# A change to a kernel

A Trainium2 kernel in Tile. Each change is traced through the code before it is run; then its result is given, and at the end why.

## The inputs

From the reference program:

~~~python
D_MODEL = 1024
BATCH = 1
SEQ = 256
DEPTH = 1
HEAD_DIM = 64
SCALE = HEAD_DIM ** -0.5
EPS = 1e-6
NEG = -1e30
DIL_PAIRS = ((128, 1), (512, 4), (2048, 16))
N_DIL_GROUPS = len(DIL_PAIRS)
HEADS_A = 8
WIDTH_A = N_DIL_GROUPS * HEADS_A * HEAD_DIM
OUT_A = HEADS_A * HEAD_DIM
ROT_DIM_A = HEAD_DIM // 4
THETA_PARTIAL = 500000.0
HEADS_B_Q = 8
HEADS_B_KV = 2
WIDTH_B_Q = HEADS_B_Q * HEAD_DIM
WIDTH_B_KV = HEADS_B_KV * HEAD_DIM
OUT_B = WIDTH_B_Q
Q_BLOCK = 128
GRID_W = 64
THETA_AXIAL = 10000.0
N_BRANCHES = 2
IN_COLS = 3 * WIDTH_A + WIDTH_B_Q + 2 * WIDTH_B_KV + N_BRANCHES * D_MODEL
N_EXPERTS = 32
TOP_K = 4
D_FF = 1024
SWIGLU_LIMIT = 7.0
SWIGLU_ALPHA = 1.702
EXPERT_BLOCK = 128
DEPTH_2 = 2
N_MIXERS = 3
GDN_DK = 128
GDN_DV = 128
GDN_HEADS = D_MODEL // GDN_DK
GDN_CONV = 4
GDN_CHUNK = 64
GDN_QK = GDN_HEADS * GDN_DK
GDN_V = GDN_HEADS * GDN_DV
GDN_IN = 2 * GDN_QK + 2 * GDN_V + 2 * GDN_HEADS
MOBA_DH = 128
MOBA_HEADS = D_MODEL // MOBA_DH
MOBA_BLOCK = 256
def setup_inputs(seed=0):
    out = dict(first_inputs(seed))
    for name, value in second_inputs(seed + 1).items():
        if name != "x":
            out[name + "_2"] = value
    return out
def setup_inputs(seed=0):
    import zlib
    import numpy as np
    out = dict(_drawn_inputs(seed))
    spreads = {}
    factors = {'qn_a': 3.053,
     'kn_a': 5.092,
     'qn_b': 3.459,
     'b_gate_up': 4.705,
     'b_down': 5.343,
     'a_norm_g_2': 22.807}
    for name, (base, spread) in spreads.items():
        noise = np.random.default_rng([zlib.crc32(name.encode()), seed]).standard_normal(out[name].shape)
        drawn = base * np.exp(spread * noise) if base else spread * noise
        out[name] = jnp.asarray(drawn.astype(out[name].dtype))
    for name, factor in factors.items():
        out[name] = (out[name] * factor).astype(out[name].dtype)
    return out
~~~

## The kernel

This version passes the check below. Parts that the changes do not touch are left out, as marked.

~~~python
import math
from contextlib import ExitStack
import numpy as np
import concourse.bass as bass
import concourse.tile as tile
from concourse import mybir
from concourse.bass import ds
from concourse._compat import with_exitstack
F32 = mybir.dt.float32
F32R = mybir.dt.float32r
I32 = mybir.dt.int32
U32 = mybir.dt.uint32
AF = mybir.ActivationFunctionType
OP = mybir.AluOpType
AX = mybir.AxisListType
D = 1024
S = 256
# ... lines 18 to 26 stand in the diff
BIAS = 9
TAIL = 5
MANUAL = {mybir.EngineType.PE, mybir.EngineType.DVE, mybir.EngineType.Activation}
ALL = MANUAL | {mybir.EngineType.Activation, mybir.EngineType.Pool}
# ... lines 31 to 36 left out
A = 8
# ... lines 38 to 47 left out
def dense_tiles():
    first, second = [], []
    def cols(plan, w, c0, n=512, nk=8):
# ... lines 51 to 55 left out
    for br, w in enumerate(("w_proj_a", "w_proj_b")):
# ... lines 57 to 80 left out
    return first, second
def bcast(ap, n):
    return bass.AP(tensor=ap.tensor, offset=ap.offset, ap=[[0, n]] + [list(x) for x in ap.ap])
class Ring:
# ... lines 85 to 91 stand in the diff
        v = self._view(place, shape)
        for n, (dst, src) in enumerate(parts):
            self.nc.sync.dma_start(dst(v), src)
            if n in between:
# ... lines 96 to 113 stand in the diff
        return v
    def free(self, i=None):
# ... lines 116 to 145 stand in the diff
        gens = [g for g in gens if next(g, 0) is None]
@with_exitstack
def kernel_body(ctx: ExitStack, tc: tile.TileContext, a, out):
    nc = tc.nc
    P = nc.NUM_PARTITIONS
    cst = ctx.enter_context(tc.tile_pool(name="cst", bufs=1))
    ringp = ctx.enter_context(tc.tile_pool(name="ringp", bufs=1))
    psum = ctx.enter_context(tc.tile_pool(name="psum", bufs=2, space=bass.MemoryType.PSUM))
    def mm_tiles(n=2):
        return [psum.tile([128, 512], F32, name="mm", bufs=4) for _ in range(n)]
    plan = []
    same = lambda v: v
    first, second = dense_tiles()
    def plan_dense(w, tiles):
        at = 0
        for i, parts in enumerate(tiles):
# ... lines 162 to 164 left out
            if w is a["w_first"] and i == 0:
                plan.append(((nk, n), [(lambda v, k=k: v[:, k:k + 2], src[:, k:k + 2]) for k in range(0, nk, 2)]))
            else:
                plan.append(((nk, n), [(same, src)]))
    plan_dense(a["w_first"], first)
    n_block1 = len(plan)
    both = {}
    for e in range(NE + 1):
        if e < NE:
            for k in range(4):
                w = a["w_gate_up"][e, k // 2]
# ... lines 176 to 182 stand in the diff
        f = {NE - 2: 0, NE - 1: NE - 4, NE: NE - 2}.get(e, 0 if e % 2 else e - 2)
        if e and f >= 0 and (f or e == 2):
            w2 = lambda f, n: a["w_down"][f // 2, n][:, f % 2 * TILE:(f % 2 + 1) * TILE].rearrange("p (k c) -> p k c", k=8)
            for n in range(2):
                if n and e == NE:
                    for k0, ks in ((0, (0, 4)), (4, (4, 6, 8))):
                        plan.append(((8, 512), [(lambda v, o=4 * h + k - k0, m=k1 - k: v[:, o:o + m], w2(f + h, 1)[:, k:k1])
                                                for k, k1 in zip(ks, ks[1:]) for h in range(2)]))
                else:
                    both[len(plan)] = a["w_down"][f // 2, n]
                    for h in range(2):
                        plan.append(((8, 512), [(same, w2(f + h, n))]))
    n_moe = len(plan)
    plan_dense(a["w_second"], second)
    def const(name, shape, src, eng=nc.scalar):
        t = cst.tile(shape, F32, name=name)
        eng.dma_start(t, src)
        return t
# ... lines 201 to 214 stand in the diff
    sp1 = b1.enter_context(ExitStack())
# ... lines 216 to 230 stand in the diff
    nc.sync.dma_start(xp[0], a["xp"][:128, :])
# ... lines 232 to 240 stand in the diff
            nc.tensor.matmul(idle[:, :128], x, x, start=True, stop=True)
    def late(pool, shape, name, src):
        t = pool.tile(shape, F32, name=name, bufs=1)
        nc.sync.dma_start(t, src)
        return t
    def rsqrt(dst, src, scale, eps):
        n = dst.shape[-1]
# ... lines 248 to 251 left out
    class Halves:
        def __init__(self, n_tiles, unit, first=0):
# ... lines 254 to 286 left out
    def dense_tok(ps, xh, xl, hv, nk, n, unit, head=1, tail=1, hooks={}, mid=None):
        nu = nk // unit
        cuts = sorted({0, nu} | set(range(min(head, nu), max(nu - tail, 0) + 1)))
        for u0, u1 in zip(cuts, cuts[1:]):
            ws = [hv.get() for _ in range(u0, u1)]
            for t in range(2):
                for k in range(u0 * unit, u1 * unit):
                    wh, wl = ws[k // unit - u0]
                    u = k % unit
                    if mid and t and u1 == nu and u == 0:
                        mid(k // unit - u0)
                    hs = xh[:, k, t * 128:(t + 1) * 128]
                    ls = xl[:, k, t * 128:(t + 1) * 128]
                    o = ps[t][:, :n]
                    nc.tensor.matmul(o, hs, wh[:, u], start=k == 0, stop=False)
                    nc.tensor.matmul(o, hs, wl[:, u], start=False, stop=False)
                    nc.tensor.matmul(o, ls, wh[:, u], start=False, stop=k == nk - 1)
            for u in range(u0, u1):
                if u in hooks:
                    hooks[u]()
    def transposed(dst_fn, src, nd, evac):
        for k in range(0, nd, 2):
            pt = psum.tile([128, 2, 256], F32, name="tp")
# ... lines 310 to 314 left out
    def halves_T(dst_h, dst_l, src, t, n):
        pt = psum.tile([128, 4, 128], F32, name="tp")
        for k in range(4):
            nc.tensor.transpose(pt[:, k], src[:, (4 * n + k) * 128:(4 * n + k + 1) * 128], ident)
        v = lambda x: x[:, 4 * n:4 * n + 4, t * 128:(t + 1) * 128]
        nc.scalar.activation(v(dst_h), pt, AF.Copy)
        yield
        nc.vector.tensor_tensor(v(dst_l), pt, v(f32(dst_h)), op=OP.subtract)
    def drain(gen):
        for _ in gen:
            pass
    hT_h = rt.tile([128, 8, S], F32R)
    hT_l = rt.tile([128, 8, S], F32R)
    start = ctx.enter_context(ExitStack())
    start.enter_context(tc.manual_schedule(engines=ALL))
# ... lines 330 to 344 left out
    hv = Halves(1, 2, 2)
    hv.ahead = -1
# ... lines 347 to 378 left out
    products(0, 3, ("hh", "lh", "hl"))
    for u in (1, 2, 3):
        products(1, u, ("hh", "lh", "hl"))
    start.close()
    start = ctx.enter_context(ExitStack())
    start.enter_context(tc.manual_schedule(engines={mybir.EngineType.Pool}))
    gqk_b = att.tile([128, 2, 64], F32, bufs=1)
    nc.sync.dma_start(gqk_b[:, 0], bcast(a["qn_b"], 128))
    nc.sync.dma_start(gqk_b[:, 1], bcast(a["kn_b"], 128))
    rope_b = late(att, [128, 2, 2, 64], "rope_b", a["c_rope_b"].rearrange("(t p) (c d) -> p t c d", p=128, c=2))
    gqk_a = att.tile([128, 2, 3, 64], F32, bufs=1)
    nc.sync.dma_start(gqk_a[:, 0], bcast(a["qn_a"], 128))
    nc.sync.dma_start(gqk_a[:, 1], bcast(a["kn_a"], 128))
# ... lines 392 to 399 stand in the diff
    start.close()
    def head_factors(sqt, nh):
        s_ = wk.tile([128, 24], F32, name="ss")
        r_ = wk.tile([128, 24], F32, name="rs")
        for t in range(2):
            c = slice(t * nh, (t + 1) * nh)
            nc.vector.tensor_reduce(s_[:, c], sqt[:, t, :nh * 64].rearrange("p (h d) -> p h d", d=64),
                                    axis=AX.X, op=OP.add)
            rsqrt(r_[:, c], s_[:, c], 1.0 / 64, 1e-6)
# ... lines 409 to 433 left out
            pt = psum.tile([128, 2, 256], F32, name="tp")
# ... lines 435 to 465 left out
            pt = psum.tile([128, 2, 256], F32, name="tp")
# ... lines 467 to 473 left out
    def att_a(hp):
        q, k, v = QA[hp], KA[hp], VA[hp]
        Pm, PT = {}, {}
        def scores(h, t):
            sc = psum.tile([128, 512], F32, name="sc")
# ... lines 479 to 493 left out
        def flip(h):
            pt = att.tile([128, 8, 128], F32, name="pt")
            for half in range(2):
                tp = psum.tile([128, 4, 128], F32, name="tp")
# ... lines 498 to 523 left out
        o = psum.tile([128, 256], F32, name="sc")
# ... lines 525 to 528 left out
    def att_b(b):
        Pm, PT = {}, {}
        def scores(x):
            sc = psum.tile([128, 2, 256], F32, name="sc")
# ... lines 533 to 546 left out
        def flip(x):
            tp = psum.tile([128, 2, 256], F32, name="tp")
# ... lines 549 to 558 left out
        o = psum.tile([128, 256], F32, name="sc")
# ... lines 560 to 573 left out
    ps = mm_tiles()
    dense_tok(ps, hT_h, hT_l, Halves(1, 4), 8, 256, 4, hooks={0: rest[H1]})
# ... lines 576 to 580 left out
    hv = Halves(12, 2)
    for hp in range(4):
# ... lines 583 to 585 left out
        for g in range(3):
            ps = mm_tiles()
            dense_tok(ps, hT_h, hT_l, hv, 8, 384, 2, hooks=rest)
# ... lines 589 to 591 left out
            else:
                for t in range(2):
                    nc.scalar.activation(VA[hp][:, t].rearrange("p g c -> p (g c)"), ps[t][:, :384], AF.Copy)
        att_b(hp)
        att_a(hp)
    sp1.close()
    split = sp1.enter_context(tc.tile_pool(name="split1b", bufs=3, reuse_waits="tile"))
    depth = 2
# ... lines 600 to 612 stand in the diff
    def gates(br):
        hv = Halves(2, 2)
        gb = wk.tile([128, D], F32, name="gb", bufs=1)
# ... lines 616 to 622 stand in the diff
                nc.scalar.activation(sig[c][:, t], sig[c][:, t], AF.Sigmoid)
    def branch(br, oh, ol):
# ... lines 625 to 631 stand in the diff
                    nc.vector.tensor_tensor(m, ps[t], g, op=OP.mult)
                else:
                    nc.vector.tensor_tensor(g, ps[t], g, op=OP.mult)
                    nc.vector.tensor_tensor(m, m, g, op=OP.add)
    gates(0)
    branch(0, oA_h, oA_l)
    gates(1)
    branch(1, oB_h, oB_l)
    mT_h, mT_l = hT_h, hT_l
    def evac_m(k, pt):
        for kk in range(2):
            nat = pt[:, kk].rearrange("p (r j i) -> p i j r", r=4, j=4)
            v = lambda t: t[:, k + kk].rearrange("p (i j r) -> p i j r", j=4, r=4)
            nc.scalar.activation(v(mT_h), nat, AF.Copy)
            nc.vector.tensor_tensor(v(mT_l), nat, v(f32(mT_h)), op=OP.subtract)
    transposed(None, merged, 8, evac_m)
# ... lines 648 to 665 stand in the diff
    h2 = rt.tile([128, 2, D], F32, name="hT_h")
    def x1_sum(t, c, y):
        s_ = slice(c * 512, (c + 1) * 512)
        nc.vector.tensor_tensor(acc[:, t, s_], y, xn[t][:, s_], op=OP.add)
        nc.scalar.activation(scratch, acc[:, t, s_], AF.Square, accum_out=ssm[:, t, c:c + 1])
        nc.vector.tensor_tensor(xn[t][:, s_], acc[:, t, s_], g_ffn_row[:, s_], op=OP.mult)
        if c:
            nc.gpsimd.tensor_tensor(ssm[:, t, 0:1], ssm[:, t, 0:1], ssm[:, t, 1:2], op=OP.add)
            rsqrt(rsm[:, t:t + 1], ssm[:, t, 0:1], 1.0 / D, 1e-6)
    def x1_T(t, c):
        pt = psum.tile([128, 4, 128], F32, name="tp")
# ... lines 677 to 695 left out
        for _ in range(n):
            nc.tensor.matmul(idle[:, :128], ident, ident, start=True, stop=True)
    hv = Halves(2, 2)
    ps = mm_tiles()
# ... lines 700 to 705 left out
    ps = mm_tiles()
# ... lines 707 to 711 left out
    rkp = psum.tile([128, 2, NE], F32, name="sc")
    with tc.manual_schedule(engines=ALL):
        dense_tok(ps, mT_h, mT_l, hv, 8, 512, 2, tail=3, mid=first_half)
# ... lines 715 to 723 left out
        nc.tensor.matmul(rkp[:, 0], ltri, sel[:, 0], start=True, stop=True)
        nc.tensor.matmul(rkp[:, 1], ones, sel[:, 0], start=True, stop=False)
        keep_warm(7)
        nc.tensor.matmul(rkp[:, 1], ltri, sel[:, 1], start=False, stop=True)
        keep_warm(4)
# ... lines 729 to 760 stand in the diff
        nc.tensor.matmul(cnt, ones, sel[:, 1], start=False, stop=True)
        cmax = mp.tile([128, 1], F32, bufs=1)
        nc.vector.tensor_reduce(cmax, cnt, axis=AX.X, op=OP.max)
        nc.vector.tensor_copy(cmaxi, cmax)
        g4 = mp.tile([128, 2, 4], F32, bufs=1)
        gsum = mp.tile([128, 4], F32, bufs=1)
        nc.vector.tensor_tensor(g4, mx8[:, :, :4], mx8[:, :, 0:1].to_broadcast([128, 2, 4]), op=OP.subtract)
        nc.scalar.activation(g4, g4, AF.Exp)
        nc.vector.tensor_reduce(gsum[:, :2], g4, axis=AX.X, op=OP.add)
        nc.vector.reciprocal(gsum[:, 2:], gsum[:, :2])
        nc.vector.tensor_tensor(g4, g4, gsum[:, 2:, None].to_broadcast([128, 2, 4]), op=OP.mult)
# ... lines 772 to 806 stand in the diff
            for f in hooks.get(k, ()):
                f()
            xk = x(k)
            for h, w in enumerate(wt(k)):
                for n in range(2):
                    nc.tensor.matmul(ps[n][64 * h:64 * h + 64], xk, w[:, n * 512:(n + 1) * 512],
                                     start=k == 0, stop=k == 7, skip_group_check=True)
        for n in range(2):
            nc.scalar.activation(gu[:, n], ps[n], AF.Copy)
    def activate(act, bias, n):
        tp = psum.tile([128, 4, 128], F32, name="tp")
# ... lines 818 to 828 left out
    def add_rows(n, lhs):
        for t in range(2):
            o = psum.tile([128, 512], F32, name="sc")
            parts = lhs(t)
            for i, (l, r) in enumerate(parts):
                nc.tensor.matmul(o, l, r, start=i == 0, stop=i == len(parts) - 1)
            s_ = acc[:, t, n * 512:(n + 1) * 512]
            nc.vector.tensor_tensor(s_, s_, o, op=OP.add)
    def overflow():
        most = nc.values_load(cmaxi[0:1, 0:1], skip_runtime_bounds_check_because="only compared")
        with tc.If(most > 64):
            with tc.For_i(0, NE // 2, 1) as e2:
                for e1 in range(2):
                    e = e2 * 2 + e1
                    rke = mp.tile([128, 2, 1], F32, name="rke", bufs=1)
                    gme = mp.tile([128, 2, 1], F32, name="gme", bufs=1)
                    be = mp.tile([128, 16], F32, name="be", bufs=1)
                    nc.vector.tensor_copy(rke, rk[:, :, ds(e, 1)])
                    nc.vector.tensor_copy(gme, gm[:, :, ds(e, 1)])
                    nc.vector.tensor_copy(be, bgu[:, ds(e * 16, 16)])
# ... lines 849 to 860 stand in the diff
                                                    .rearrange("a p f -> p (a f)"))
                            return w_
                        def wt(k):
# ... lines 864 to 870 stand in the diff
                        for k in range(8):
                            w_ = weights(*((a["w_down"][ds(e2, 1)], n, e1 * TILE + k * 512) for n in range(2)))
# ... lines 873 to 887 stand in the diff
                            add_rows(n, lambda t: [(gT[:, t], y[:64, n])])
    def from_ring(k):
        w = ring.get() if k % 2 == 0 else ring.tiles[ring.at - 1]
        for h in range(2):
            yield w[:, k % 2, h * 1024:(h + 1) * 1024]
        if k % 2:
# ... lines 894 to 928 stand in the diff
            for k in range(8):
                for f in (hooks0, hooks)[n].get(k, ()):
                    f()
                for h in range(2):
                    nc.tensor.matmul(ps[n][64 * h:64 * h + 64], acts[e + h][:, k], w(h, k),
# ... lines 934 to 1008 stand in the diff
    class Stream:
        def __init__(self):
            self.q, self.cur, self.pos, self.ahead = [], None, 0, AHEAD
            self.n, self.pool = 0, 0
        def _emit(self):
            if self.cur is None:
                if ring.at not in ring.tiles:
                    return False
                self.pos, self.cur = 0, ring.get()
                self.unit = {256: 4, 1024: 1}.get(self.cur.shape[2], 2)
            src = self.cur[:, self.pos:self.pos + self.unit].rearrange("p a b -> p (a b)")
            n = src.shape[1]
# ... lines 1021 to 1039 left out
    hv = Stream()
    def feat_unit(ps, nf, unit, k):
        wh, wl = hv.get()
        for u in range(unit):
            for f in range(nf):
                c = slice(f * 128, (f + 1) * 128)
                o = ps(f)
                first = k + u == 0 and f % 2 == 0
# ... lines 1048 to 1058 left out
        def add(self, t, n, y):
            x = res_t[:, t, n * 512:(n + 1) * 512]
            nc.vector.scalar_tensor_tensor(x, x, ALPHA, y, op0=OP.mult, op1=OP.add)
# ... lines 1062 to 1082 left out
    def boundary(r, tail, ps, head):
        first, rest = [], {}
        def transpose(t, n):
            rest[t, n] = to_xT(t, n)
            next(rest[t, n])
# ... lines 1088 to 1097 left out
        hv.ahead = AHEAD
# ... lines 1099 to 1116 left out
    class OutProj:
        def __init__(self, oh, ol):
            self.oh, self.ol = oh, ol
        def first(self):
# ... lines 1121 to 1139 left out
        def second(self, ln, pool, head, row=None):
# ... lines 1141 to 1157 left out
    def ffn(i, ln, last, head):
        with tc.tile_pool(name="ff1_%d" % i, bufs=1, reuse_waits="tile") as fr, tc.tile_pool(name="ff2_%d" % i, bufs=2, reuse_waits="tile") as fw:
# ... lines 1160 to 1162 left out
            s_ = fw.tile([128, 2, 256], F32, name="silu")
# ... lines 1164 to 1170 left out
            for j in range(1, 11):
# ... lines 1172 to 1175 left out
                s_ = fw.tile([128, 2, 256], F32, name="silu")
# ... lines 1177 to 1198 left out
    def gdn(head):
        with tc.tile_pool(name="gd1", bufs=1, reuse_waits="tile") as gr, tc.tile_pool(name="gd2", bufs=2, reuse_waits="tile") as gw:
# ... lines 1201 to 1278 left out
                gp = psum.tile([128, 3, 8], F32, name="sc")
# ... lines 1280 to 1287 left out
                        rp = psum.tile([128, 4, 128], F32, name="sc")
# ... lines 1289 to 1355 left out
                    tq = psum.tile([128, 2, 2, 128], F32, name="tp")
# ... lines 1357 to 1364 left out
                tpv = psum.tile([128, 2, 2, 128], F32, name="tp")
# ... lines 1366 to 1385 left out
                    kk_ = psum.tile([128, 2, 2, 128], F32, name="sc")
# ... lines 1387 to 1403 left out
                    ps = psum.tile([128, 4, 64], F32, name="sc")
# ... lines 1405 to 1410 left out
                tx = psum.tile([128, 4, 64], F32, name="tp")
# ... lines 1412 to 1425 left out
                    ps = psum.tile([128, 4, 2, 64], F32, name="sc")
# ... lines 1427 to 1441 left out
                pw = psum.tile([128, 4, 128], F32, name="sc")
# ... lines 1443 to 1452 left out
                p0 = psum.tile([128, 2, 128], F32, name="sc")
# ... lines 1454 to 1457 left out
                p1 = psum.tile([128, 2, 128], F32, name="sc")
# ... lines 1459 to 1464 left out
                po = psum.tile([128, 2, 2, 128], F32, name="sc")
# ... lines 1466 to 1511 left out
                    to = psum.tile([128, 2, 256], F32, name="tp")
# ... lines 1513 to 1545 left out
    def moba(head):
        with tc.tile_pool(name="mo1", bufs=1, reuse_waits="tile") as gr, tc.tile_pool(name="mo2", bufs=2, reuse_waits="tile") as gw:
# ... lines 1548 to 1557 left out
            def heads(i, half, first=False):
# ... lines 1559 to 1567 left out
                tmp = gw.tile([128, 2, 4, 32], F32, name="rt")
# ... lines 1569 to 1573 left out
                T[i, half] = gw.tile([128, 4, S], F32, name="qT%d" % i)
                for h in range(0, 4, 2):
                    tp = psum.tile([128, 2, 256], F32, name="tp")
# ... lines 1577 to 1580 left out
            def values(half):
# ... lines 1582 to 1584 left out
                vs[half] = gw.tile([128, 2, 4, 128], F32, name="v")
                for t in range(2):
                    nc.scalar.activation(vs[half][:, t].rearrange("p h d -> p (h d)"), ps[t], AF.Copy)
            def scores(h):
                half, h4 = divmod(h, 4)
                sp = psum.tile([128, 2, 256], F32, name="sc")
# ... lines 1591 to 1609 left out
                tp = psum.tile([128, 3, 128], F32, name="tp")
# ... lines 1611 to 1615 left out
            def apply(h):
                half, h4 = divmod(h, 4)
                v, pt = vs[half], pts[h]
                o = psum.tile([128, 256], F32, name="sc")
                nc.tensor.matmul(o, v[:, 0, h4], pt[:, 0:2].rearrange("p a b -> p (a b)"), start=True, stop=False,
                                 skip_group_check=True)
# ... lines 1622 to 1646 left out
def host_layouts(inputs):
    f = np.float32
    A = {k: np.asarray(v) for k, v in inputs.items()}
    r = {}
    x = A["x"].reshape(S, D)
    r["x"] = x
    perm = np.arange(S).reshape(16, 4, 4).transpose(2, 1, 0).reshape(S)
    r["xp"] = x[perm]
    wi = A["w_in"]
# ... lines 1656 to 1663 stand in the diff
    W["w_proj_b"] = A["w_proj_b"].reshape(2, 4, 64, D).transpose(1, 0, 2, 3).reshape(512, D)
    r["norm_ffn_row"] = A["norm_ffn_g"]
    r["b_router"] = A["b_router"]
    r["b_gate_up"] = A["b_gate_up"].reshape(NE, 16, 128).transpose(2, 0, 1).reshape(128, NE * 16)
    r["c_iota"] = np.arange(64, dtype=f)
    r["c_ltri"] = np.triu(np.ones((128, 128), f), 1)
    r["norm_mix_g"] = A["norm_mix_g"]
    r["norm_ffn_g"] = A["norm_ffn_g"].reshape(8, 128).T
    r["qn_a"], r["kn_a"] = A["qn_a"], A["kn_a"]
    r["qn_b"], r["kn_b"] = A["qn_b"], A["kn_b"]
    r["b_gate"] = A["b_gate"].reshape(-1)
    r["c_ident"] = np.eye(128, dtype=f)
# ... lines 1676 to 1683 left out
    for T in range(2):
        rows = own == T
# ... lines 1686 to 1695 left out
    cc, sc = angles(t % 64, 16, 10000.0)
# ... lines 1697 to 1711 left out
    first, second = dense_tiles()
# ... lines 1713 to 1720 left out
    for l in range(6):
        b = i >> l
        m = (b[:, None] % 2 == 1) & (b[None, :] == b[:, None] - 1)
        lv.append(np.tile(m.T if l == 0 else m, (2, 1)))
    lv.append(np.tile(np.eye(64), (2, 1)))
# ... lines 1726 to 1745 left out
~~~

## The check

Each version is built for the chip and then run in the instruction-level simulator with its race detector on. The run must end, and the outputs must be finite and agree with the reference within bounds. A version can fail by a data race, a semaphore race, a deadlock, NaN or inf, wrong values, a read of memory that it has not written, or a refusal by the build. The simulator fills memory that was never written with NaN and refuses most reads of bytes that still belong to an earlier tile. Tile gives a tile its slot at its first write; tiles of one tag take their slots in the order in which the code first writes them, while other ready work may be reordered; a deadlock over slots is found when the kernel is built.

## Change 1, to the kernel above

~~~diff
--- before.py
+++ after.py
@@ -18,9 +18,9 @@
 NE = 32
 NEG = -1e30
 TILE = 4096
-PAIRS = 5
-APART = 4
-ATEND = 4
+PLACES = 11
+APART = 20
+ATEND = 8
 H1, H2 = 1, 3
 SP1 = 5
 OVER = 16
@@ -85,7 +85,7 @@
     def __init__(self, nc, plan, both, first, end):
         self.nc, self.plan, self.both, self.first, self.end = nc, plan, both, first, end
         self.tiles, self.at, self.next, self.home = {}, 0, 0, {}
-        self.pairs, self.kept = {}, ()
+        self.places, self.kept, self.half = [], (), None
     def _load(self, i, place, between={}):
         shape, parts = self.plan[i]
         self.home[i] = place
@@ -96,18 +96,20 @@
                 between[n]()
         self.tiles[i] = v
     def _view(self, place, shape):
-        return place[:, :int(np.prod(shape))].rearrange("p (a b) -> p a b", a=shape[0])
+        t, n = place
+        return t[:, n * TILE:n * TILE + int(np.prod(shape))].rearrange("p (a b) -> p a b", a=shape[0])
     def load(self, place, between={}):
         while self.next in self.tiles:
             self.next += 1
         if self.next < len(self.plan):
             self._load(self.next, place, between)
-    def ahead(self, i, places):
-        self.x0, self.xi, self.places = i, 0, places
-    def load_ahead(self):
-        if self.xi < len(self.places):
-            self._load(self.x0 + self.xi, self.places[self.xi])
-            self.xi += 1
+    def expert(self):
+        i = self.first + self.xi
+        self._load(i, self.places[self.xi])
+        self.xi += 1
+    def ahead(self):
+        if self.xi < 5:
+            self.expert()
     def get(self):
         v = self.tiles[self.at]
         self.at += 1
@@ -116,30 +118,34 @@
         i = self.at - 1 if i is None else i
         self.tiles[i] = None
         if self.first <= i < self.end:
-            self._refill(*divmod(i - self.first, 2))
+            self._refill(i, i + len(self.places))
         else:
             self.load(self.home[i])
-    def _refill(self, j, m):
-        old, i = self.first + 2 * j, self.first + 2 * (j + PAIRS)
+    def _refill(self, old, i):
+        place = self.home[old]
+        if old == self.out:
+            self.gone = place
+            return
+        i -= old > self.out
         if i >= self.end:
-            if any(self.home[old + m] is k for k in self.kept):
-                self.load(self.home[old + m])
+            if place in self.kept:
+                self.load(place)
             return
-        k = (j + PAIRS) % PAIRS
-        if callable(self.pairs[k]):
-            if not m:
-                return
-            self.pairs[k] = self.pairs[k]()
-        whole, halves = self.pairs[k]
-        if whole is None or i not in self.both or j < APART or i >= self.end - 2 * ATEND:
-            if m and self.home[old] is not halves[0]:
-                self._load(i, halves[0])
-            self._load(i + m, halves[m])
-        elif m:
-            self.nc.sync.dma_start(whole, self.both[i])
+        k = i - self.first
+        if k % 2 and self.half is not None:
+            t, n = self.half
+            self.half = None
+            self.nc.sync.dma_start(t[:, n * TILE:(n + 2) * TILE], self.both[i - 1])
             for h in range(2):
-                self.home[i + h] = halves[h]
-                self.tiles[i + h] = self._view(halves[h], self.plan[i + h][0])
+                self.home[i - 1 + h] = t, n + h
+                self.tiles[i - 1 + h] = self._view((t, n + h), self.plan[i - 1 + h][0])
+            return
+        beside = self.places[(self.places.index(place) + 1) % len(self.places)]
+        if (k % 2 == 0 and beside[0] is place[0] and beside[1] == place[1] + 1 and i in self.both
+                and APART <= k and i < self.end - ATEND):
+            self.half = place
+            return
+        self._load(i, place)
 def lockstep(*gens):
     gens = list(gens)
     while gens:
@@ -176,7 +182,7 @@
                 if k % 2 == 0:
                     both[len(plan)] = w
                 src = w[:, k % 2 * TILE:(k % 2 + 1) * TILE].rearrange("p (k c) -> p k c", k=2)
-                if len(plan) == n_block1 + 2 * PAIRS:
+                if len(plan) == n_block1 + PLACES:
                     plan.append(((2, 2048), [(lambda v, i=i: v[:, i:i + 1], src[:, i:i + 1]) for i in range(2)]))
                 else:
                     plan.append(((2, 2048), [(same, src)]))
@@ -201,14 +207,13 @@
     rt = ctx.enter_context(tc.tile_pool(name="resT", bufs=1, reuse_waits="tile"))
     rs1 = ctx.enter_context(ExitStack())
     res = rs1.enter_context(tc.tile_pool(name="res1", bufs=1))
-    ringx = rs1.enter_context(tc.tile_pool(name="ringx", bufs=1, reuse_waits="tile"))
     ring = Ring(nc, plan, both, n_block1, n_moe)
     def places(pool, n):
         t = pool.tile([128, n * TILE], F32, name="ring%d" % n)
-        return t, [t[:, i * TILE:(i + 1) * TILE] for i in range(n)]
-    kept, kept2 = places(ringp, 2)
-    _, (lone,) = places(ringx, 1)
-    ring.kept = kept2
+        return [(t, i) for i in range(n)]
+    three = places(ringp, 3)
+    ring.kept = three[:2]
+    ring.out = n_moe - 14
     right = ctx.enter_context(ExitStack())
     b1 = ctx.enter_context(ExitStack())
     wk = b1.enter_context(tc.tile_pool(name="wk1", bufs=2))
@@ -216,15 +221,14 @@
     split = sp1.enter_context(tc.tile_pool(name="split1", bufs=SP1))
     depth = SP1 - 1
     att = right.enter_context(tc.tile_pool(name="att", bufs=2, side="right"))
-    oA = res.tile([128, 2, 4, S], F32R, name="oA")
+    oA_h, oA_l = [res.tile([128, 4, S], F32R, name=n) for n in ("oA_h", "oA_l")]
     oB = res.tile([128, 2, 4, S], F32R, name="oB")
-    oA_h, oA_l, oB_h, oB_l = oA[:, 0], oA[:, 1], oB[:, 0], oB[:, 1]
+    oB_h, oB_l = oB[:, 0], oB[:, 1]
     mhalf = cst.tile([128, 32], F32)
     nc.gpsimd.memset(mhalf, -0.5)
-    one = cst.tile([1, 128], F32)
-    nc.gpsimd.memset(one, 1.0)
     ones = cst.tile([128, 128], F32)
     nc.gpsimd.memset(ones, 1.0)
+    one = ones[:1]
     xp = [att.tile([128, D], F32, name="pt") for t in range(2)]
     g_row = wk.tile([128, D], F32, name="tmp4")
     nc.scalar.dma_start(g_row[:1], a["norm_mix_g"][None, :])
@@ -232,9 +236,9 @@
     ident = const("ident", [128, 128], a["c_ident"])
     warm = cst.tile([128, 1], F32)
     nc.scalar.activation(warm, mhalf[:, 0:1], AF.Exp)
-    ring.load(kept2[1], {0: lambda: nc.sync.dma_start(xp[1], a["xp"][128:, :])})
-    ring.load(lone)
-    ring.load(kept2[0])
+    ring.load(three[2], {0: lambda: nc.sync.dma_start(xp[1], a["xp"][128:, :])})
+    ring.load(three[0])
+    ring.load(three[1])
     def stay_warm(n, x):
         idle = psum.tile([128, 512], F32, name="mm", bufs=4)
         for _ in range(n):
@@ -392,8 +396,6 @@
     rope_a = late(att, [128, 2, 2, 16], "rope_a", a["c_rope_a"].rearrange("(t p) (c d) -> p t c d", p=128, c=2))
     maskA = late(att, [128, 2, 512], "maskA", a["c_mask_a"].rearrange("(t p) k -> p t k", p=128))
     iota64 = const("iota64", [128, 64], bcast(a["c_iota"], 128), nc.sync)
-    ltri = const("ltri", [128, 128], a["c_ltri"], nc.sync)
-    b_router = const("b_router", [128, NE], bcast(a["b_router"], 128), nc.sync)
     g_ffn = const("g_ffn", [128, 8], a["norm_ffn_g"], nc.sync)
     wr = late(wk, [128, 8, NE], "wr", a["w_router"].rearrange("(k p) e -> p k e", p=128))
     nc.gpsimd.tensor_tensor(wr, wr, g_ffn[:, :, None].to_broadcast([128, 8, NE]), op=OP.mult)
@@ -600,13 +602,8 @@
     right.close()
     b2 = right
     extra = b2.enter_context(tc.tile_pool(name="extra", bufs=1, side="right", reuse_waits="tile"))
-    four, four4 = places(extra, 4)
-    _, (fifth,) = places(extra, 1)
-    ring.ahead(n_block1, four4 + [fifth])
-    for k in range(2):
-        ring.pairs[k] = four[:, 2 * k * TILE:2 * (k + 1) * TILE], four4[2 * k:2 * k + 2]
-    ring.pairs[2] = None, [fifth, lone]
-    ring.pairs[3] = kept, kept2
+    ring.places = places(extra, 5) + three
+    ring.xi = 0
     acc = cst.tile([128, 2, D], F32)
     merged = acc
     sig = {}
@@ -616,7 +613,7 @@
         tc.keep_in_program_order(nc.gpsimd.dma_start(gb, bcast(a["b_gate"][br * D:(br + 1) * D], 128)))
         for c in range(2):
             ps = mm_tiles()
-            dense_tok(ps, hT_h, hT_l, hv, 8, 512, 2, hooks={1: ring.load_ahead})
+            dense_tok(ps, hT_h, hT_l, hv, 8, 512, 2, hooks={1: ring.ahead})
             sig[c] = wk.tile([128, 2, 512], F32, name="tmp4")
             for t in range(2):
                 nc.vector.tensor_tensor(sig[c][:, t], ps[t], gb[:, c * 512:(c + 1) * 512], op=OP.add)
@@ -625,7 +622,7 @@
         hv = Halves(1, 2)
         for c in range(2):
             ps = mm_tiles()
-            dense_tok(ps, oh, ol, hv, 4, 512, 2, hooks={0: ring.load_ahead} if br + c == 0 else {})
+            dense_tok(ps, oh, ol, hv, 4, 512, 2, hooks={0: ring.ahead} if br + c == 0 else {})
             for t in range(2):
                 m, g = merged[:, t, c * 512:(c + 1) * 512], sig[c][:, t]
                 if br == 0:
@@ -648,18 +645,20 @@
     xn = [wk.tile([128, D], F32, name="tmp4") for t in range(2)]
     for t in range(2):
         nc.sync.dma_start(xn[t], a["x"][t * 128:(t + 1) * 128, :])
-    x1T = res.tile([128, 2, 4, S], F32, name="oA")
-    x1T = [x1T[:, c] for c in range(2)]
+    x1T = [res.tile([128, 4, S], F32, name=n) for n in ("oA_h", "oA_l")]
     rows_ = res.tile([128, 2, D], F32, name="oB")
-    g_ffn_row, scratch = rows_[:, 0], rows_[:, 1, :512]
+    g_ffn_row, scratch, spare = rows_[:, 0], rows_[:, 1, :512], rows_[:, 1, 768:]
+    ltri, b_router = rows_[:, 1, 512:640], rows_[:, 1, 640:640 + NE]
+    lg = rows_[:, 1, 704:768].rearrange("p (t e) -> p t e", t=2)
+    nc.gpsimd.dma_start(ltri, a["c_ltri"])
+    nc.gpsimd.dma_start(b_router, bcast(a["b_router"], 128))
     nc.gpsimd.dma_start(g_ffn_row, bcast(a["norm_ffn_row"], 128))
     ssm = cst.tile([128, 2, 2], F32)
     rsm = cst.tile([128, 2], F32)
-    lg = cst.tile([128, 2, NE], F32)
     mx8 = cst.tile([128, 2, 8], F32)
     ix8 = cst.tile([128, 2, 8], U32)
     ixf = cst.tile([128, 2, 8], F32)
-    oh = cst.tile([128, 2, 4, NE], F32)
+    oh = spare.rearrange("p (t j e) -> p t j e", t=2, j=4)
     sel = cst.tile([128, 2, NE], F32)
     rk = cst.tile([128, 2, NE], F32)
     lps = [psum.tile([128, NE], F32, name="sc") for t in range(2)]
@@ -729,32 +728,30 @@
         nc.vector.scalar_tensor_tensor(rk, rkp, 1.0, sel, op0=OP.add, op1=OP.mult)
         nc.vector.tensor_scalar(rk, rk, -1.0, None, op0=OP.add)
     sp1.close()
-    more = [ExitStack(), ExitStack()]
-    def one_more(i):
-        pool = more[i].enter_context(tc.tile_pool(name="extra%d" % (2 + i), bufs=1, side="right", reuse_waits="tile"))
-        _, (p,) = places(pool, 1)
-        ring.load(p)
-    def side_by_side():
-        more[1].close()
-        more[0].close()
-        pool = b2.enter_context(tc.tile_pool(name="extra4", bufs=1, side="right", reuse_waits="tile"))
-        return places(pool, 2)
-    one_more(0)
+    def more(name, n):
+        pool = b2.enter_context(tc.tile_pool(name=name, bufs=1, side="right", reuse_waits="tile"))
+        for p in places(pool, n):
+            ring.places.append(p)
+            ring.xi = len(ring.places) - 1
+            ring.expert()
+    more("extra2", 1)
     b1.close()
-    one_more(1)
-    ring.pairs[4] = side_by_side
+    more("extra3", 2)
     mp = b2.enter_context(tc.tile_pool(name="mp", bufs=2, reuse_waits="tile"))
     gm = mp.tile([128, 2, NE], F32, bufs=1)
     cmaxi = mp.tile([128, 1], I32, bufs=1)
-    bgu = mp.tile([128, NE * 16], F32, bufs=1)
+    low = rt.tile([128, 2 * D], F32, name="hT_l")
+    xe = low[:, :D].rearrange("p (k c) -> p k c", k=8)
+    psel2 = low[:, D:D + 256].rearrange("p (t j c) -> p t j c", t=2, j=2)
+    gmT = low[:, D + 256:D + 512]
+    bgu = low[:, D + 512:]
     nc.gpsimd.dma_start(bgu, a["b_gate_up"])
-    bias = res.tile([128, 2, D], F32, name="oA")
-    b_down, gmT = bias[:NE, 0], bias[:NE, 1, :256]
-    nc.gpsimd.dma_start(b_down, a["b_down"])
-    xe = rt.tile([128, 8, 256], F32, name="hT_l")
-    gs = res.tile([128, 2, D], F32, name="oB")
-    gu = gs[:, 0].rearrange("p (n c) -> p n c", n=2)
-    small = gs[:, 1].rearrange("p (i j c) -> p i j c", i=4, j=4)
+    high = res.tile([128, D], F32, name="oA_l")
+    def act_of(e):
+        t, n = (high, 0) if e < NE - 2 else ring.gone
+        return t[:, n * TILE + 512 * (e % 2):n * TILE + 512 * (e % 2 + 1)].rearrange("p (k c) -> p k c", k=8)
+    gu = rows_[:, 0].rearrange("p (n c) -> p n c", n=2)
+    small = rows_[:, 1, :768].rearrange("p (i j c) -> p i j c", i=3, j=4)
     def gates_of_experts():
         cnt = psum.tile([128, NE], F32, name="sc")
         nc.tensor.matmul(cnt, ones, sel[:, 0], start=True, stop=False)
@@ -772,35 +769,35 @@
         for t in range(2):
             nc.vector.tensor_tensor(oh[:, t], oh[:, t], g4[:, t, :, None].to_broadcast([128, 4, NE]), op=OP.mult)
         nc.vector.tensor_reduce(gm, oh.rearrange("p t j e -> p t e j"), axis=AX.X, op=OP.add)
+        nc.gpsimd.dma_start(spare, a["b_down"])
     def down_bias():
+        g4 = gu[:, 0, :256].rearrange("p (t q e) -> p t q e", t=2, q=4)
+        nc.vector.tensor_copy(g4, gm[:, :, None, :].to_broadcast([128, 2, 4, NE]))
         tp = psum.tile([128, 2, 128], F32, name="tp")
         for t in range(2):
-            nc.tensor.transpose(tp[:NE, t], gm[:, t], ident)
-        nc.vector.tensor_copy(gmT, tp[:NE].rearrange("p a b -> p (a b)"))
+            nc.tensor.transpose(tp[:, t], gu[:, 0, t * 128:(t + 1) * 128], ident)
+        nc.vector.tensor_copy(gmT, tp.rearrange("p a b -> p (a b)"))
         for t in range(2):
-            for n in range(2):
-                o = psum.tile([128, 512], F32, name="sc")
-                nc.tensor.matmul(o, gmT[:, t * 128:(t + 1) * 128], b_down[:, n * 512:(n + 1) * 512],
-                                 start=True, stop=True)
-                s_ = acc[:, t, n * 512:(n + 1) * 512]
+            for q in range(4):
+                p = slice(32 * q, 32 * (q + 1))
+                o = psum.tile([128, 256], F32, name="sc")
+                nc.tensor.matmul(o, gmT[p, t * 128:(t + 1) * 128], spare[p], start=True, stop=True)
+                s_ = acc[:, t, q * 256:(q + 1) * 256]
                 nc.vector.tensor_tensor(s_, s_, o, op=OP.add)
-    def gather(rks, n, xe):
-        ps = mp.tile([128, 2, n, 64], F32, name="psel%d" % n, bufs=1)
-        for j in range(0, n, 2):
-            m = min(2, n)
-            for t in range(2):
-                nc.vector.tensor_tensor(ps[:, t, j:j + m], iota64[:, None, :].to_broadcast([128, m, 64]),
-                                        rks(t)[:, j:j + m, None].to_broadcast([128, m, 64]), op=OP.is_equal)
-        def chunk(k, j=0, m=n):
-            tp = psum.tile([128, 2, 256], F32, name="tp")
-            w = m * 64
+    def gather(rks, n, ps, xe):
+        for t in range(2):
+            nc.vector.tensor_tensor(ps[:, t], iota64[:, None, :].to_broadcast([128, n, 64]),
+                                    rks(t)[:, :, None].to_broadcast([128, n, 64]), op=OP.is_equal)
+        def chunk(k):
+            w = n * 64
+            tp = psum.tile([128, 2, w], F32, name="tp")
             for kk in range(2):
                 c = slice((k + kk) * 128, (k + kk + 1) * 128)
                 for t in range(2):
-                    r = ps[:, t, j:j + m].rearrange("p a b -> p (a b)")
-                    nc.tensor.matmul(tp[:, kk, :w], h2[:, t, c], r, start=t == 0, stop=t == 1)
-            nc.scalar.activation(xe[:, k:k + 2, j * 64:j * 64 + w], tp[:, :, :w], AF.Copy)
-        return ps, chunk
+                    r = ps[:, t].rearrange("p a b -> p (a b)")
+                    nc.tensor.matmul(tp[:, kk], h2[:, t, c], r, start=t == 0, stop=t == 1)
+            nc.scalar.activation(xe[:, k:k + 2], tp, AF.Copy)
+        return chunk
     def gate_up(x, wt, hooks={}):
         ps = mm_tiles()
         for k in range(8):
@@ -849,12 +846,13 @@
                     for w in range(1, 4):
                         rkw = mp.tile([128, 2, 1], F32, name="rkw", bufs=1)
                         nc.vector.tensor_scalar(rkw, rke, -64.0 * w, None, op0=OP.add)
-                        xo = mp.tile([128, 8, 64], F32, name="y2", bufs=1)
-                        _, chunk = gather(lambda t: rkw[:, t], 1, xo)
+                        yo = res.tile([128, D], F32, name="oA_h")
+                        xo = yo[:, :512].rearrange("p (k c) -> p k c", k=8)
+                        chunk = gather(lambda t: rkw[:, t], 1, spare[:, 128:].rearrange("p (t j c) -> p t j c", t=2, j=1), xo)
                         for k in range(0, 8, 2):
                             chunk(k)
                         def weights(*parts):
-                            w_ = gs[:, 0]
+                            w_ = rows_[:, 0]
                             n = 1024 // len(parts)
                             for i, (w, j, c) in enumerate(parts):
                                 nc.gpsimd.dma_start(w_[:, i * n:(i + 1) * n], w[:, j, :, c:c + n]
@@ -864,7 +862,7 @@
                             for h in range(2):
                                 yield weights((a["w_gate_up"][ds(e, 1)], k // 4, k % 4 * 2048 + h * 1024))
                         gate_up(lambda k: xo[:, k], wt)
-                        act = mp.tile([128, 8, 64], F32, name="y2", bufs=1)
+                        act = yo[:, 512:].rearrange("p (k c) -> p k c", k=8)
                         for n in range(2):
                             activate(act, be, n)
                         ps = mm_tiles()
@@ -873,15 +871,15 @@
                             for n in range(2):
                                 nc.tensor.matmul(ps[n][:64], act[:, k], w_[:, n * 512:(n + 1) * 512],
                                                  start=k == 0, stop=k == 7, skip_group_check=True)
-                        y = mp.tile([128, 2, 512], F32, name="y2", bufs=1)
+                        y = yo.rearrange("p (n c) -> p n c", n=2)
                         for n in range(2):
                             nc.scalar.activation(y[:64, n], ps[n][:64], AF.Copy)
-                        g = small[:, 3].rearrange("p a b -> p (a b)").rearrange("p (t c) -> p t c", t=2)
+                        g = spare[:, :128].rearrange("p (t c) -> p t c", t=2)
                         tp = psum.tile([128, 2, 128], F32, name="tp")
                         for t in range(2):
-                            nc.vector.tensor_scalar(g[:, t, :64], iota64, rkw[:, t], gme[:, t],
+                            nc.vector.tensor_scalar(g[:, t], iota64, rkw[:, t], gme[:, t],
                                                     op0=OP.is_equal, op1=OP.mult)
-                            nc.tensor.transpose(tp[:64, t], g[:, t, :64], ident)
+                            nc.tensor.transpose(tp[:64, t], g[:, t], ident)
                         gT = gu[:64, 0, :256].rearrange("p (t c) -> p t c", t=2)
                         nc.vector.tensor_copy(gT, tp[:64])
                         for n in range(2):
@@ -894,35 +892,32 @@
             ring.free()
     acts, group, pair = {}, {}, {}
     def select(e):
-        group["ps"], group["chunk"] = gather(lambda t: rk[:, t, e:e + 4], 4, xe)
-    def turn():
-        ps = group["ps"].rearrange("p t (j h) c -> p t j (h c)", h=2)
-        e = group["e"]
-        pT = mp.tile([128, 2, 2, 128], F32R, name="pT", bufs=1)
-        gc = mp.tile([128, 2], F32, name="gc", bufs=2)
-        tp = psum.tile([128, 2, 2, 128], F32, name="tp")
-        gp = psum.tile([128, 2, 2], F32, name="sc")
-        for j in range(2):
-            for t in range(2):
-                nc.tensor.transpose(tp[:, j, t], ps[:, t, j], ident)
-            for t in range(2):
-                nc.tensor.matmul(gp[:, j], ps[:, t, j], gm[:, t, e + 2 * j:e + 2 * j + 2], start=t == 0, stop=t == 1)
+        group["chunk"] = gather(lambda t: rk[:, t, e:e + 2], 2, psel2, xe)
+    def turn(e):
+        ps = psel2.rearrange("p t h c -> p t (h c)")
+        gc = mp.tile([128, 1], F32, name="gc", bufs=2)
+        pT = mp.tile([128, 2, 128], F32R, name="pT", bufs=1)
+        tp = psum.tile([128, 2, 128], F32, name="tp")
+        gp = psum.tile([128, 2], F32, name="sc")
+        for t in range(2):
+            nc.tensor.transpose(tp[:, t], ps[:, t], ident)
+        for t in range(2):
+            nc.tensor.matmul(gp, ps[:, t], gm[:, t, e:e + 2], start=t == 0, stop=t == 1)
         nc.scalar.activation(pT, tp, AF.Copy)
         for h in range(2):
-            nc.vector.tensor_copy(gc[64 * h:64 * h + 64], gp[64 * h:64 * h + 64, :, h])
-        group["pT"], group["gc"] = pT, gc
-    def rows(j, n):
-        y = mp.tile([128, 2, 512], F32R, name="y2", bufs=1)
-        gc = group["gc"][:, j:j + 1]
+            nc.vector.tensor_copy(gc[64 * h:64 * h + 64], gp[64 * h:64 * h + 64, h:h + 1])
+        group["gc"], group["pT"] = gc, pT
+    def rows(n):
+        y = res.tile([128, 2, 512], F32R, name="oA_h")
+        gc = group["gc"]
         nc.scalar.activation(y[:, 0], pair["ps"][n], AF.Copy, scale=gc)
         nc.vector.scalar_tensor_tensor(y[:, 1], pair["ps"][n], gc, f32(y[:, 0]), op0=OP.mult, op1=OP.subtract)
         pair["y"] = y
-    def combine(j, n):
+    def combine(n):
         y, pT = pair["y"], group["pT"]
-        add_rows(n, lambda t: [(pT[:, j, t], y[:, 0]), (pT[:, j, t], y[:, 1])])
+        add_rows(n, lambda t: [(pT[:, t], y[:, 0]), (pT[:, t], y[:, 1])])
     def down(e, hooks={}, hooks0={}):
         ps = pair["ps"] = mm_tiles()
-        j = e // 2 % 2
         for n in range(2):
             w2 = [ring.get(), ring.get()]
             w = lambda h, k: w2[k // 4][:, 4 * h + k % 4] if n and e == NE - 2 else w2[h][:, k]
@@ -934,75 +929,69 @@
                                      start=k == 0, stop=k == 7, skip_group_check=True)
             ring.free(ring.at - 2)
             ring.free(ring.at - 1)
-            rows(j, n)
+            rows(n)
     def half_of(e, n):
         def go():
             if n == 0:
-                acts[e] = (mp.tile([128, 8, 64], F32, name="act") if e < NE - 2 else
-                           bias[:, e % 2, 256:768].rearrange("p (k c) -> p k c", k=8))
+                acts[e] = act_of(e)
             activate(acts[e], bgu[:, e * 16:(e + 1) * 16], n)
         return go
     order_ = ExitStack()
     order_.enter_context(tc.manual_schedule(engines=ALL))
     select(0)
-    group["e"] = 0
     for k in (0, 2):
-        group["chunk"](k, 0, 2)
+        group["chunk"](k)
     for e in range(NE):
         hooks = {k: [] for k in range(8)}
         add = lambda k, f, *args: hooks[k].append(lambda: f(*args))
+        chunk = lambda k: group["chunk"](k)
         if e == 0:
-            add(1, group["chunk"], 4, 0, 2)
-            add(3, group["chunk"], 6, 0, 2)
+            add(1, chunk, 4)
+            add(3, chunk, 6)
             add(6, gates_of_experts)
-        elif e % 4 == 0:
-            add(1, lambda: group["chunk"](4))
-            add(4, lambda: group["chunk"](6))
-        if e == BIAS:
-            add(4, down_bias)
-        if e == 1:
-            for k in range(0, 8, 2):
-                add(7 if k > 3 else 5, group["chunk"], k, 2, 2)
+        elif e % 2 == 0:
+            add(1, chunk, 2)
+            add(3, chunk, 4)
+            add(5, chunk, 6)
         if e and e != OVER + 1:
             o = 0 if e % 2 and e > 2 else 2
             hooks[o].append(half_of(e - 1, 0))
             hooks[o + 1].append(half_of(e - 1, 1))
             if e % 2 and 2 < e < NE - 1:
-                add(3, combine, (e - 3) // 2 % 2, 1)
-        if e % 4 == 1:
-            add(6, turn)
-        if e % 4 == 3 and e < NE - 1:
-            add(4, select, e + 1)
-            add(5, lambda: group["chunk"](0))
-            add(7, lambda: group["chunk"](2))
-        o = e % 4 * 64
+                add(3, combine, 1)
+        if e == BIAS:
+            add(4, down_bias)
+        if e % 2 and e < NE - 1:
+            add(5, turn, e - 1)
+            add(6, select, e + 1)
+            add(7, chunk, 0)
+        o = e % 2 * 64
         gate_up(lambda k: xe[:, k, o:o + 64], from_ring, hooks)
         if e % 2 == 0 and 0 < e < NE - 2:
-            j = (e - 2) // 2 % 2
-            down(e - 2, {3: [lambda: combine(j, 0)]})
-        if e % 4 == 0:
-            group["e"] = e
+            down(e - 2, {3: [lambda: combine(0)]})
         if e == OVER:
-            combine(j, 1)
+            combine(1)
             for n in range(2):
                 half_of(e, n)()
             order_.close()
             overflow()
             order_.enter_context(tc.manual_schedule(engines=ALL))
-    xT_h = rt.tile([128, 8, S], F32R, name="hT_h")
-    xT_l = rt.tile([128, 8, S], F32R, name="hT_l")
     res_t = acc
+    xT = {}
     def to_xT(t, n):
-        return halves_T(xT_h, xT_l, res_t[:, t], t, n)
+        if not xT:
+            xT["h"], xT["l"] = [rt.tile([128, 8, S], F32R, name="hT_" + x) for x in "hl"]
+        return halves_T(xT["h"], xT["l"], res_t[:, t], t, n)
     def first_columns():
         for t in range(2):
             drain(to_xT(t, 0))
-    down(NE - 4, {3: [lambda: combine(0, 0)]}, {2 + n: [half_of(NE - 1, n)] for n in range(2)})
-    down(NE - 2, {3: [lambda: combine(1, 0)], 6: [first_columns]}, {3: [lambda: combine(0, 1)]})
-    combine(1, 1)
+    down(NE - 4, {3: [lambda: combine(0)]}, {2 + n: [half_of(NE - 1, n)] for n in range(2)})
+    down(NE - 2, {3: [lambda: combine(0)], 6: [first_columns]}, {3: [lambda: combine(1)], 5: [lambda: turn(NE - 2)]})
+    combine(1)
     for t in range(2):
         drain(to_xT(t, 1))
     order_.close()
+    xT_h, xT_l = xT["h"], xT["l"]
     right.close()
     rs1.close()
     splitp = ctx.enter_context(tc.tile_pool(name="split2", bufs=SPLITS, side="right", reuse_waits="tile"))
@@ -1656,8 +1645,8 @@
     W = {}
     W["w_in"] = np.concatenate([wi[:, :4608].reshape(D, 3, 3, 4, 128).transpose(0, 3, 1, 2, 4).reshape(D, 4608),
                                 wi[:, 4608:]], 1)
-    for n in ("w_router", "b_down"):
-        r[n] = A[n]
+    r["w_router"] = A["w_router"]
+    r["b_down"] = A["b_down"].reshape(NE, 4, 256).transpose(1, 0, 2).reshape(128, 256)
     r["w_gate_up"] = A["w_gate_up"].reshape(NE, 2, 4, 128, 2048).transpose(0, 1, 3, 2, 4).reshape(NE, 2, 128, 2 * TILE)
     r["w_down"] = A["w_down"].reshape(NE // 2, 2, 8, 128, 2, 512).transpose(0, 4, 3, 1, 2, 5).reshape(NE // 2, 2, 128, 2 * TILE)
     W["w_proj_a"], W["w_out"] = A["w_proj_a"], A["w_out"]
~~~

### Trace

1. The hunks, in order.
- Constants: `PLACES = 11`, `APART = 20`, `ATEND = 8`.
- `Ring`: a place becomes `(tile, n)`; `expert`/`ahead` replace `load_ahead`; `_refill` is rewritten with `out`, `gone`, `half`.
- Plan: the split load moves to index `n_block1 + 11`.
- `ringx` is removed; `three = places(ringp, 3)`; `ring.out = n_moe - 14`.
- `oA` splits into tags `oA_h`, `oA_l`; `one = ones[:1]`.
- `ltri`, `b_router`, `lg`, `oh` move into `rows_` (tag `oB`).
- `places(extra, 5)`, `more("extra2", 1)`, `more("extra3", 2)`.
- `low` (tag `hT_l`) holds `xe`, `psel2`, `gmT`, `bgu`; `high` takes tag `oA_l`; `gu` and `small` move into `rows_`.
- `b_down` is loaded into `spare`; `down_bias` uses four 32-partition row tiles into "sc" PSUM tiles.
- `gather`, `turn`, `rows`, `combine` work on pairs of experts; `y` and `yo` take tag `oA_h`.
- `xT_h`/`xT_l` are allocated at first use; the host layout of `b_down` changes.

2. Ring start. `ahead` is called four times in `gates` and once in `branch`, so k = 0..4 go to `places[0..4]`. Block-1 frees call `load(home)`, which skips loaded indices. The last three frees therefore load k = 5, 6, 7 into `three`, in cyclic order.
- `load` order is `three[2]`, `three[0]`, `three[1]`, so plan i sits at `three[(i+2)%3]` if frees are in order. Then `n_block1+5` lands in `three[(n_block1+7)%3]`.
- `n_block1` comes from lines left out. `_refill` uses `self.home[old]`, so for a load into one place any mapping stays consistent.
- `more` loads k = 8 and then, after `b1.close()`, 9 and 10. All 11 are loaded once.

3. Paired refill. An even k sets `half = place` when the next place is adjacent in the same tile. The following odd k is triggered by the free of `old+1`, and the DMA writes `t[:, n*TILE:(n+2)*TILE]`.
- The question is whether `home[old+1]` is `(t, n+1)`. With cyclic homes in list order it is, and homes keep period 11 in k up to `out`.
- If the rotation in `three` is off list order, the pair would overwrite the wrong place. The starting choice `three[2]` is what sets this, and `n_block1` is not printed, so this is not decided here.

4. After `out`. The expert plan holds 128 gate tiles and 64 down tiles, so k runs 0..191 and `out` is k = 178.
- Its place becomes `gone`. For old > 178, i = old+10: 179→189, 180→190, 181→191. Index 189 is the one 178 would have loaded, so nothing is skipped.
- Pairing stops at `i < end - 8`, i.e. k < 184. The last pair is 182/183, from olds 171/172, before `out`.
- From old 182 onward only `kept` places reload. Olds 182..191 cover the ten remaining places.
- 178 mod 11 = 2, a place in `extra`, so both kept places are refilled.

5. Timing of `ring.gone`. The plan's tail is: e = 31 gate tiles, four down tiles for f = 28, four for f = 30.
- The last 8 are 184..191, gate 31 is 180..183 and gate 30 is 176..179. At e = 30 the plan gives f = 0 and the test `(f or e == 2)` fails, so no down tiles sit there.
- k = 178 is freed inside `gate_up` of e = 30. `act_of(30)` runs in the hooks of e = 31, so `gone` exists by then.
- Acts 30 and 31 use columns 0..1023 of that place. Acts 28 and 29 stay in `high` until `down(28)`, so they do not collide.

6. `high` reuse. Act e sits in half e%2.
- `down(e-2)` runs after `gate_up(e)` for even e and reads acts e-2 and e-1.
- Act e is written in the hooks of e+1, after that down. At `OVER`, `half_of(16)` follows `down(14)`. Each read precedes the overwrite.

7. `xe` and `psel2`. At odd e, `chunk 0` at k = 7 rewrites `xe[:, 0:2]`, already consumed at k = 0, 1.
- At even e above 0, chunks 2, 4, 6 are written at k = 1, 3, 5, before their use at k = 2, 4, 6. Expert e+1 then reads columns 64..127.
- `turn(e-1)` at k = 5 reads `psel2` before `select` at k = 6 rewrites it.
- `pT` (bufs 1) of the previous pair is last read by `combine(1)` at k = 3, before `turn` at k = 5.
- At e = 1, `turn(0)` needs `gm`, written at e = 0, k = 6.
- At e = 31 there is no turn, so `down(28)` uses `turn(28)` from e = 29.

8. The tail. `down(30)` with n = 0 runs `combine(1)` at k = 3 with pair 28's `y` and `pT`, then `turn(30)` at k = 5, then `rows(0)` with the new `gc`.
- For n = 1, `combine(0)` runs at k = 3 and `first_columns` at k = 6.
- `first_columns` allocates `hT_l` and `hT_h`. `low` is last read by `turn(30)` and by `half_of(31)`, both earlier. `h2` is last read by chunk 6 at e = 30. The single slots are released with no cycle.

9. `rows_` aliases. Row 1 holds `scratch` 0..511, `ltri` 512..639, `b_router` 640..671, `lg` 704..767, `spare` 768..1023.
- `small` covers 0..767 and is first written by `activate` at e = 1, after the router's reads of `ltri` and `lg`.
- Index 3 of `small` is gone. The overflow use is replaced; `activate`'s body is left out.
- `oh` is read into `gm` before the `b_down` DMA overwrites `spare`; Tile tracks that WAR on one tile.

10. `down_bias` at e = 9, k = 4. It overwrites `gu[:, 0, :256]`.
- For e = 9, o = 0, so `half_of(8)` reads `gu` at k = 0, 1, earlier. `gu` is next written after k = 7.
- The transpose gives partition 32q+e = `gm[token, e]`. Host row 32q+e is `b_down[e, q*256:]`, which matches.
- `spare` is reused in overflow only at e = 16, after this point.

11. Row tiles. The Trainium skill, "PSUM — Partial Sum Buffer", states that different row tiles must not write one bank at the same time.
- Each matmul gets its own "sc" tile with two slots. A slot is reused only after the DVE add releases it, so the writes are ordered.
- For q = 3 the operands start at partition 96. The Trainium skill, "TensorE: Matmul & The Clock Gate", lists 0/32/64/96 as tile positions, though it notes a quadrant-3 limit for an XBUS column group. The output here starts at partition 0 and spans all 128.

12. Overflow. `yo` takes tag `oA_h` after `combine(1)` has released `y`.
- `xo` and `act` are disjoint halves, and `y` overwrites both after their matmuls.
- `weights` and `gu` share `rows_[:, 0]`, as with `gs` earlier; `gu` is written after the k loop.
- The selector in `spare[:, 128:]` and `g` in `spare[:, :128]` are disjoint.

13. Dtypes and space. `y` and `pT` stay F32R, and `low` is F32 with F32 partners.
- The ring grows from 10 to 11 places, 176 KiB.
- In the expert phase `res` holds 4+4+8 KiB, `rt` 16 KiB and `acc` 8 KiB, giving 216 KiB against the old 160+16+16+8 plus a larger `mp`.
- This exceeds the roughly 208 KiB that the Trainium skill, "SBUF — State Buffer", gives with the 16 KiB descriptor scratch reserved.
- In bytes: 180224 + 16384 + 16384 + 8192 = 221184, with `ident`, `ones`, `iota64`, `sel`, `rk` and `mp` adding about 4000.
- The old total was 204800, plus `bgu` 2048, `psel4` 2048, `pT` 2048, `y2` 4096, `act` 4096 and constants of about 4500, above 223600. That version builds, so the limit in force lies above 208 KiB. The new total of about 225000 is under 229376.
- The exact limit is not printed.

14. Weighing. No printed line shows a certain fault. The open points are space, the rotation in `three`, and the row tile at 96. The riskiest new access is the paired DMA over two places, closed by the `beside[1] == place[1] + 1` test with cyclic homes. The forecast is a pass, with a build refusal for space next.

Verdict before the run: it passes the check (chance of passing: 62 in 100).

### Result

The version passed the check.

## Why change 1 passed

A near version failed with a data race:

~~~text
PsumBankConflict: PSUM bank conflict (core 0): PE WRITE(sc_3754) and the earlier PE WRITE(sc_3754) both use PSUM bank 6, partitions 0-31, and nothing orders them: the earlier instruction is PE instruction #2063 and engine PE is only synchronized with PE instructions through #2062. PSUM collision: two Tensor Engine matmuls from different row tiles (stationary operands at SBUF partitions 0 and 32, tiling mode 32x128) write the same PSUM bank quadrant (partitions 0-127 and 0-127) without ordering. The PE array runs different row tiles of one tiling mode concurrently; on trn2 this is NRT error 1004 (PSUM_COLLISION) at 4 or more fp32 columns per matmul and silently wrong sums at 1-2 columns.
[cut]
~~~

From that version to this one:

~~~diff
--- before.py
+++ after.py
@@ -779,11 +779,9 @@
         nc.vector.tensor_copy(gmT, tp.rearrange("p a b -> p (a b)"))
         for t in range(2):
-            for n in range(2):
-                o = psum.tile([128, 512], F32, name="sc")
-                for q in range(2):
-                    p = slice(32 * (2 * n + q), 32 * (2 * n + q + 1))
-                    nc.tensor.matmul(o[:, q * 256:(q + 1) * 256], gmT[p, t * 128:(t + 1) * 128], spare[p],
-                                     start=True, stop=True, skip_group_check=True)
-                s_ = acc[:, t, n * 512:(n + 1) * 512]
+            for q in range(4):
+                p = slice(32 * q, 32 * (q + 1))
+                o = psum.tile([128, 256], F32, name="sc")
+                nc.tensor.matmul(o, gmT[p, t * 128:(t + 1) * 128], spare[p], start=True, stop=True)
+                s_ = acc[:, t, q * 256:(q + 1) * 256]
                 nc.vector.tensor_tensor(s_, s_, o, op=OP.add)
     def gather(rks, n, ps, xe):
~~~

The weakest place was the new `down_bias`. The host now lays `b_down` out as four blocks of 32 partitions, so the matmuls read `gmT[p, ...]` and `spare[p]` at partitions 0, 32, 64 and 96. These are four different row tiles of the PE array.

The deciding rule is in the Trainium skill, "PSUM — Partial Sum Buffer": different row tiles must not write one bank at the same time, even in disjoint columns. The message states the same rule.

The near version allocated one `[128, 512]` tile and wrote `o[:, q * 256:(q + 1) * 256]` for q = 0 and 1 with only queue order between them. The message names both writes as `sc_3754` in bank 6, with stationary operands at partitions 0 and 32, which is the n = 0 pair; n = 1 starts at 64 and 96.

This version has `o = psum.tile([128, 256], F32, name="sc")` inside `for q in range(4)`. Each row tile gets its own tile, padded to a bank. A slot of the tag returns only after the add `tensor_tensor(s_, s_, o, op=OP.add)` has read it, so two writes into one bank are ordered through VectorE. The old `down_bias` was safe because each "sc" tile took one matmul from partition 0.

The row tile at partition 96 on a chip is not run.

The trace in hindsight. The forecast was right. Step 11 decided it: one "sc" tile per row tile, with slot reuse behind the VectorE add.

Step 2 has one false formula, "`three[(n_block1+7)%3]`". The five expert tiles loaded ahead are skipped, so `n_block1+5` takes the place that `n_block1-3` frees, which by the step's own mapping is `three[(n_block1+2)%3]`. The sums of step 13 hold: 204800 + 2048 + 2048 + 2048 + 4096 + 4096 + 4500 = 223636, and 221184.

The rotation in `three` in steps 2 and 3, and with it the last pair in step 4, rested on the unprinted `n_block1`. "178 mod 11 = 2, a place in `extra`" did not, since k counts from `n_block1` and k = 0..4 go to `extra`. Step 9 rested on the unprinted body of `activate`. Step 13's constants were estimates.

The pass settles space, the rotation in `three` and the build's acceptance of partition 96, for build and simulator only.

To carry over. When a change splits a matmul's operands over start partitions 0, 32, 64 and 96, check that no two of those row tiles of one tiling mode write the same PSUM bank quadrant without ordering. Disjoint columns of one bank quadrant do not separate them; a tile for each, a wait or an explicit drain does.
